# A change to a kernel

A Trainium2 kernel in Tile. Each change is traced through the code before it is run; then its result is given, and at the end why.

## The inputs

From the reference program:

~~~python
D_MODEL = 1024
BATCH = 1
SEQ = 256
DEPTH = 2
GRID_W = 64
CTX_LEN = 256
N_MIXERS = 2
RET_HEADS = 4
RET_QK_DIM = D_MODEL // RET_HEADS
RET_V_DIM = 2 * D_MODEL // RET_HEADS
RET_CHUNK = 128
NAT_HEAD_DIM = 32
NAT_HEADS = D_MODEL // NAT_HEAD_DIM
NAT_WIN_ROWS = 8
NAT_WIN_COLS = 16
MLP_HIDDEN = 4 * D_MODEL
ROPE_BASE = 10000.0
LN_EPS = 1e-5
DN_ALPHA = (2.0 * DEPTH) ** 0.25
DN_BETA = (8.0 * DEPTH) ** -0.25
N_RET_LAYERS = (DEPTH + 1) // 2
N_NAT_LAYERS = DEPTH // 2
kernel_name = 'hybrid_retention_natten_dit'
_drawn_inputs = setup_inputs
def setup_inputs(seed: int = 0) -> dict:
    key = jax.random.key(seed)
    ks = jax.random.split(key, 17)
    f32 = jnp.float32
    def nrm(k, shape, scale):
        return jax.random.normal(k, shape, f32) * scale
    qk_w = RET_HEADS * RET_QK_DIM
    v_w = RET_HEADS * RET_V_DIM
    base_decay = jnp.log(-jnp.log(1.0 - 2.0 ** (-5.0 - jnp.arange(RET_HEADS, dtype=f32))))
    return {
        'x': nrm(ks[0], (BATCH, SEQ, D_MODEL), 1.0),
        'c': nrm(ks[1], (BATCH, D_MODEL), 1.0),
        'ctx': nrm(ks[2], (BATCH, CTX_LEN, D_MODEL), 1.0),
        'c_ctx': nrm(ks[3], (D_MODEL,), 1.0),
        'ada_w': nrm(ks[4], (DEPTH, D_MODEL, 6 * D_MODEL), 0.5 * D_MODEL ** -0.5),
        'ada_b': nrm(ks[5], (DEPTH, 6 * D_MODEL), 0.02),
        'ret_w_in': nrm(ks[6], (N_RET_LAYERS, D_MODEL, 2 * qk_w + 2 * v_w), D_MODEL ** -0.5),
        'ret_w_o': nrm(ks[7], (N_RET_LAYERS, v_w, D_MODEL), DN_BETA * v_w ** -0.5),
        'ret_decay': base_decay + nrm(ks[8], (N_RET_LAYERS, 2, RET_HEADS), 0.1),
        'nat_w_in': nrm(ks[9], (N_NAT_LAYERS, D_MODEL, 3 * D_MODEL), D_MODEL ** -0.5),
        'nat_w_o': nrm(ks[10], (N_NAT_LAYERS, D_MODEL, D_MODEL), DN_BETA * D_MODEL ** -0.5),
        'nat_rpb': nrm(ks[11], (N_NAT_LAYERS, NAT_HEADS, 2 * NAT_WIN_ROWS - 1, 2 * NAT_WIN_COLS - 1), 0.1),
        'mlp_w1': nrm(ks[12], (DEPTH, D_MODEL, MLP_HIDDEN), D_MODEL ** -0.5),
        'mlp_w2': nrm(ks[13], (DEPTH, MLP_HIDDEN, D_MODEL), DN_BETA * MLP_HIDDEN ** -0.5),
        'ln_g': 1.0 + nrm(ks[14], (DEPTH, 2, D_MODEL), 0.02),
        'ln_b': nrm(ks[15], (DEPTH, 2, D_MODEL), 0.02),
    }
def setup_inputs(seed=0):
    import zlib
    import numpy as np
    out = dict(_drawn_inputs(seed))
    spreads = {}
    factors = {'ada_b': 3.274, 'nat_rpb': 64.0}
    for name, (base, spread) in spreads.items():
        noise = np.random.default_rng([zlib.crc32(name.encode()), seed]).standard_normal(out[name].shape)
        drawn = base * np.exp(spread * noise) if base else spread * noise
        out[name] = jnp.asarray(drawn.astype(out[name].dtype))
    for name, factor in factors.items():
        out[name] = (out[name] * factor).astype(out[name].dtype)
    return out
~~~

## The kernel

This version passes the check below. Parts that the changes do not touch are left out, as marked.

~~~python
import math
from contextlib import ExitStack
import numpy as np
import concourse.bass as bass
import concourse.tile as tile
from concourse import mybir
from concourse._compat import with_exitstack
F32 = mybir.dt.float32
F32R = mybir.dt.float32r
AF = mybir.ActivationFunctionType
ALU = mybir.AluOpType
PSUM = bass.MemoryType.PSUM
DRAM = bass.MemoryType.DRAM
P = 128
D = 1024
KC = D // P
NT = 512
NLAT = 256
GRID_W = 64
RH = 4
DK = 256
DV = 512
NH = 32
HD = 32
HID = 4096
EPS = 1e-5
ALPHA = (2.0 * 2) ** 0.25
BIG = 1.0e30
CONST_COLS = {}
def make_consts():
    f = np.float32
    parts = []
    def add(name, a):
        off = sum(p.shape[1] for p in parts)
        CONST_COLS[name] = (off, a.shape[1])
        parts.append(a.astype(f))
# ... lines 37 to 46 left out
    inside = (kc[None, :] >= cs[:, None]) & (kc[None, :] < cs[:, None] + 16)
    add("wmask", np.where(inside, 0.0, BIG))
    inv = f(1.0) / (f(10000.0) ** (np.arange(0, 128, 2, dtype=f) / f(128.0)))
    row = np.arange(NLAT // GRID_W).astype(f)
    col = np.arange(GRID_W).astype(f)
    inv2 = inv[p % 64]
    for nm, ax in (("row", row), ("col", col)):
        ang = (ax[None, :] * inv2[:, None]).astype(f)
        add("cos" + nm, np.cos(ang))
        sg = np.where(p < 64, 1.0, -1.0)[:, None]
        add("sin" + nm, np.sin(ang) * sg)
    base = np.concatenate(parts, axis=1)
    d = (np.arange(384)[None, :] - 128 - p[:, None]).astype(f)
    return np.ascontiguousarray(base, dtype=f), np.ascontiguousarray(d)
CONSTS, DIST = make_consts()
class InOrder:
    def __init__(self, tc, engine, on):
        self.tc, self.engine, self.on = tc, engine, on
    def __getattr__(self, name):
        f = getattr(self.engine, name)
        def call(*args, **kwargs):
            r = f(*args, **kwargs)
            return self.tc.keep_in_program_order(r) if self.on else r
        return call
PIN = {"sync"}
# ... lines 72 to 94 left out
):
    nc = tc.nc
    pe, act, dve, pool, sp = (
        InOrder(tc, getattr(nc, e), e in PIN)
        for e in ("tensor", "scalar", "vector", "gpsimd", "sync")
    )
    ec = ctx.enter_context
    WB = 5
    cpool = ec(tc.tile_pool(name="cpool", bufs=1))
    rawp = ec(tc.tile_pool(name="rawp", bufs=4))
    hip = ec(tc.tile_pool(name="hip", bufs=WB))
    lop = ec(tc.tile_pool(name="lop", bufs=WB))
    smp = ec(tc.tile_pool(name="smp", bufs=4))
    scp = ec(tc.tile_pool(name="scp", bufs=8))
    arena = ec(tc.tile_pool(name="arena", bufs=1))
    dram = ec(tc.tile_pool(name="dram", bufs=1, space=DRAM))
    psp = ec(tc.tile_pool(name="psp", bufs=8, space=PSUM))
    uid = [0]
    def nm(s):
        uid[0] += 1
        return f"{s}_{uid[0]}"
    def bank(s="ps"):
        return psp.tile([P, 512], F32, tag="ps", name=nm(s))
    def slot(i, shape, dt, s):
        return arena.tile(shape, dt, tag=f"s{i}", name=nm(s))
    def scr(s, dt=F32):
        return scp.tile([P, 512], dt, tag="scr", name=nm(s))
    def tsl(t):
        return slice(t * P, (t + 1) * P)
    def split(raw_ap, hi_ap, lo_ap, eng=None):
        act.copy(out=hi_ap, in_=raw_ap)
        (eng or dve).tensor_sub(out=lo_ap, in0=raw_ap, in1=hi_ap.bitcast(F32))
    def mm3(o, a, b, start, stop):
        (ah, al), (bh, bl) = a, b
        pe.matmul(o, lhsT=ah, rhs=bh, start=start, stop=False)
        pe.matmul(o, lhsT=ah, rhs=bl, start=False, stop=False)
        pe.matmul(o, lhsT=al, rhs=bh, start=False, stop=stop)
    specs = []
    def w_rows(wt, r0, nr, c0, ncol):
        specs.append((wt[r0 : r0 + nr, c0 : c0 + ncol], nr // P, ncol))
    WI, WO = ret_w_in[0], ret_w_o[0]
# ... lines 136 to 152 left out
    def spec_w1(l, f0):
        for u in range(2):
            w_rows(mlp_w1[l], 512 * u, 512, f0, 256)
    for hf in range(2):
        for fp in range(8):
            spec_w1(0, hf * 2048 + fp * 256)
        for half in range(2):
            for u in range(8):
                w_rows(mlp_w2[0], hf * 2048 + u * 256, 256, half * 512, 512)
    NW, NWO = nat_w_in[0], nat_w_o[0]
    def spec_nq(base, gp):
        for u in range(2):
            w_rows(NW, 512 * u, 512, base + gp * 256, 256)
    def spec_nv(half):
        for u in range(4):
            w_rows(NW, 256 * u, 256, 2 * D + half * 512, 512)
    for kind, i in (
        ("q", 0), ("q", 1), ("q", 2), ("k", 0), ("v", 0), ("k", 1), ("k", 2), ("v", 1), ("q", 3), ("k", 3)
    ):
        if kind == "v":
            spec_nv(i)
        else:
            spec_nq(D if kind == "k" else 0, i)
    for u in range(4):
        for half in range(2):
# ... lines 178 to 185 left out
    def take(n, ahead=WB):
        first = taken[0]
        while len(units) < min(first + max(n, ahead), len(specs)):
            src, k, ncol = specs[len(units)]
            raw = rawp.tile([P, k, ncol], F32, tag="raw", name=nm("raw"))
            sp.dma_start(out=raw[:], in_=src.rearrange("(k p) n -> p k n", p=P))
            hi = hip.tile([P, k, ncol], F32R, tag="hi", name=nm("hi"))
            lo = lop.tile([P, k, ncol], F32R, tag="lo", name=nm("lo"))
            split(raw[:], hi[:], lo[:])
            units.append((hi, lo))
        taken[0] = first + n
        return units[first : first + n]
    cst = cpool.tile([P, CONSTS.shape[1]], F32, tag="cst", name="cst")
    crow = cpool.tile([96, P], F32, tag="crow", name="crow")
    sp.dma_start(out=crow[0:8, :], in_=c.rearrange("a (k p) -> (a k) p", p=P))
    act.dma_start(out=crow[8:16, :], in_=c_ctx.rearrange("(k p) -> k p", p=P))
    sp.dma_start(out=cst[:], in_=consts)
    act.dma_start(out=crow[16:48, :], in_=ln_g.rearrange("l i (k p) -> (l i k) p", p=P))
    act.dma_start(out=crow[48:80, :], in_=ln_b.rearrange("l i (k p) -> (l i k) p", p=P))
    def cv(name, p0=0, p1=P):
        o, w = CONST_COLS[name]
        return cst[p0:p1, o : o + w]
    ident = cv("ident")
    lnT = cpool.tile([P, 2, 2, 2, KC], F32, tag="lnT", name="lnT")
    cT = cpool.tile([P, KC, 16, 2], F32, tag="cT", name="cT")
    scol = cpool.tile([P, 2, KC], F32, tag="scol", name="scol")
    pc = bank("pc")
    pe.transpose(pc[:, 0:80], crow[0:80, :], ident[0:80, 0:80])
    act.activation(out=scol[:].rearrange("p a k -> p (a k)"), in_=pc[:, 0:16], func=AF.Silu)
    for t in range(2):
        dve.tensor_copy(
            out=cT[:, :, :, t], in_=scol[:, t, :].unsqueeze(2).broadcast_to([P, KC, 16])
        )
    dve.tensor_copy(out=lnT[:].rearrange("p a b c k -> p (a b c k)"), in_=pc[:, 16:80])
    lns = dram.tile([64, P], F32, tag="lns", name="lns")
    lsc = scr("lsc")
    pool.tensor_scalar_mul(out=lsc[0:80, :P], in0=crow[0:80, :], scalar1=ALPHA)
    act.dma_start(out=lns[:], in_=lsc[16:80, :P])
    mhalf = cpool.tile([P, 1], F32, tag="mhalf", name="mhalf")
    dve.memset(mhalf[:], -0.5)
    RR = [cpool.tile([P, 2, D], F32, tag=f"R{t}", name=f"R{t}") for t in range(2)]
    R = [RR[t // 2][:, t % 2, :] for t in range(4)]
    NRPB = NH * 15 * 31
    rpb_copies = dram.tile([64, NRPB], F32, tag="rpbc", name="rpb_copies")
    rpb_base = rpb_copies[:]
    mods = {}
    grow = {}
    for l in range(2):
        for w in range(2):
            mods[l, w] = cpool.tile([P, 2, KC, 2], F32, tag=f"mod{l}{w}", name=f"mod{l}{w}")
            grow[l, w] = dram.tile([2, D], F32, tag=f"grow{l}{w}", name=f"grow{l}{w}")
    def ada_load(l, k, offs):
        raw = rawp.tile([P, 2, 512], F32, tag="raw", name=nm("rawa"))
        w_ap = ada_w[l]
        sp.dma_start(
            out=raw[:],
            in_=bass.AP(
                w_ap.tensor,
                w_ap.offset + k * P * 6 * D + offs[0],
                [[6 * D, P], [offs[1] - offs[0], 2], [1, 512]],
            ),
        )
        return raw
    def ada_quarter_load(i, ss):
        raws = []
        for kh in range(2):
            raw = slot(ss[kh], [P, 2, 4, 256], F32, "rawq")
            for s in range(2):
                w_ap = ada_w[0][512 * kh : 512 * kh + 512, s * D + 256 * i : s * D + 256 * i + 256]
                sp.dma_start(out=raw[:, s], in_=w_ap.rearrange("(k p) n -> p k n", p=P))
            raws.append(raw)
        return raws
    def ada_bias(l, offs, nb):
        brow = smp.tile([P, 256], F32, tag="brow", name=nm("brow"), bufs=1)
        ab = ada_b[l]
        for i in range(2):
            sp.dma_start(
                out=brow[64 * i : 64 * i + 64, :nb],
                in_=bass.AP(ab.tensor, ab.offset + offs[i], [[nb, 2], [0, 32], [1, nb]]),
            )
        return brow
    def ada_mm(pr, k, nb, rhs):
        lhsT = cT[:, k, :, :].rearrange("p a t -> p (a t)")
        for j in range(4):
            pe.matmul(
                pr[32 * j : 32 * j + 32, 0:nb],
                lhsT=lhsT,
                rhs=rhs(j),
                start=(k == 0),
                stop=(k == KC - 1),
                tile_position=(0, 32 * j),
            )
    def ada_columns(l, w, pr, brow, nb, c0):
        ni = nb // P
        row = smp.tile([P, 256], F32, tag="row", name=nm("row"), bufs=1)
        dve.tensor_add(out=row[:, :nb], in0=pr[:, 0:nb], in1=brow[:, :nb])
        for i in range(ni):
            pe.matmul(
                pr[:, 256 + 8 * i : 264 + 8 * i],
                lhsT=row[:, i * P : (i + 1) * P],
                rhs=cv("sel"),
                start=True,
                stop=True,
            )
        m = mods[l, w]
        for s in range(2):
            src = pr[:, 256 : 256 + 8 * ni].rearrange("p (i s j t) -> p s j i t", i=ni, s=2, j=2)[:, s]
            dst = m[:, s, c0 : c0 + 2 * ni, :].rearrange("p (j i) t -> p j i t", i=ni)
            dve.tensor_scalar_add(out=dst, in0=src, scalar1=float(s))
    def bg_stream():
        plan = []
        for l, w, part in (
            [(0, 0, 2), (0, 1, 0), (0, 1, 1), (0, 1, 2)]
            + [(1, 0, 0), (1, 0, 1), (1, 0, 2), (1, 1, 0), (1, 1, 1), (1, 1, 2)]
        ):
            sh, sc, g = 3 * w * D, (3 * w + 1) * D, (3 * w + 2) * D
            offs = (sh + 512 * part, sc + 512 * part) if part < 2 else (g, g + 512)
            for k in range(KC):
                plan.append((l, w, part, offs, k))
        nxt = ada_load(plan[0][0], plan[0][4], plan[0][3])
        yield
        for n, (l, w, part, offs, k) in enumerate(plan):
            raw = nxt
            if n + 1 < len(plan):
                nl, _, _, noffs, nk = plan[n + 1]
                nxt = ada_load(nl, nk, noffs)
            if k == 0:
                brow = ada_bias(l, offs, 256)
                pr = bank("pada")
            ada_mm(pr, k, 256, lambda j: raw[:, j // 2, (j % 2) * 256 : (j % 2 + 1) * 256])
            if k == KC - 1:
                if part < 2:
                    ada_columns(l, w, pr, brow, 256, 4 * part)
                else:
                    row = smp.tile([P, 256], F32, tag="row", name=nm("row"), bufs=1)
                    dve.tensor_add(out=row[:], in0=pr[:, 0:256], in1=brow[:])
                    for j in range(4):
                        act.dma_start(
                            out=grow[l, w][:, 256 * j : 256 * j + 256], in_=row[32 * j : 32 * j + 2, :]
                        )
            yield
    bgs = bg_stream()
    bg_done = [0]
    def bg(n=1):
        for _ in range(n):
            bg_done[0] += 1
            next(bgs, None)
    def bg_until(n):
        while bg_done[0] < n:
            bg()
    def load_gate(l, w, nt=2):
        G = cpool.tile([P, 2, D], F32, tag="G", name=nm("G"))
        gt = grow[l, w]
        for t in range(nt):
            act.dma_start(out=G[:, t, :], in_=gt[t : t + 1, :].broadcast_to([P, D]))
        return G
    hTh = cpool.tile([P, KC, NT], F32R, tag="hTh", name="hTh")
    hTl = cpool.tile([P, KC, NT], F32R, tag="hTl", name="hTl")
    def hs(k, a, b):
        return hTh[:, k, a:b], hTl[:, k, a:b]
    def modulate(src, t, A, B, quick=False):
        pts = []
        for half in range(2):
            pt = bank("pt")
            for i in range(4):
                pe.transpose(pt[:, tsl(i)], src[:, tsl(4 * half + i)], ident)
            pts.append(pt)
        for half in range(2):
            pt = pts[half]
            tmp = scr("aff")
            for i in range(4):
                k = 4 * half + i
                a, b = A[:, k, t // 2 : t // 2 + 1], B[:, k, t // 2 : t // 2 + 1]
                if i % 2 == 0:
                    dve.tensor_scalar(
                        out=tmp[:, tsl(i)], in0=pt[:, tsl(i)], scalar1=a, scalar2=b, op0=ALU.mult, op1=ALU.add
                    )
                else:
                    act.activation(
                        out=tmp[:, tsl(i)], in_=pt[:, tsl(i)], func=AF.Identity, scale=a, bias=b
                    )
            ks = slice(4 * half, 4 * half + 4)
            split(
                tmp[:].rearrange("p (k t) -> p k t", k=4), hTh[:, ks, tsl(t)], hTl[:, ks, tsl(t)],
                pool if t % 2 == 0 and not quick else dve,
            )
    def fold(l_ln, i_ln, l, w):
        AB = smp.tile([P, 2, KC, 2], F32, tag="AB", name=nm("AB"), bufs=1)
        m = mods[l, w]
        g = lnT[:, 0, l_ln, i_ln, :].unsqueeze(2).broadcast_to([P, KC, 2])
        b = lnT[:, 1, l_ln, i_ln, :].unsqueeze(2).broadcast_to([P, KC, 2])
        pool.tensor_mul(out=AB[:, 0], in0=m[:, 1], in1=g)
        pool.tensor_mul(out=AB[:, 1], in0=m[:, 1], in1=b)
        pool.tensor_add(out=AB[:, 1], in0=AB[:, 1], in1=m[:, 0])
        return AB[:, 0], AB[:, 1]
    def ln_tiles(gb, l, i, scaled=True):
        for a in range(2):
            if scaled:
                r = ((a * 2 + l) * 2 + i) * KC
                src = lns[r : r + KC, :].rearrange("(o k) p -> o (k p)", o=1)
            else:
                src = (ln_g, ln_b)[a][l, i : i + 1, :]
            sp.dma_start(out=gb[:, a, :], in_=src.broadcast_to([P, D]))
    def rstd_of(mv):
        r = smp.tile([P, 1], F32, tag="rstd", name=nm("rstd"))
        pool.tensor_scalar_add(out=r[:], in0=mv[:, 1:2], scalar1=EPS)
        pool.tensor_tensor(out=r[:], in0=r[:], in1=mhalf[:], op=ALU.pow)
        return r
    stats = {}
    def stat(t, half):
        if half == 0:
            stats[t] = smp.tile([P, 2, 6], F32, tag="st", name=nm("st"))
        dve.bn_stats(out=stats[t][:, half, :], in_=R[t][:, half * 512 : (half + 1) * 512])
    def normalize(t, xn, quick=False):
        mv = smp.tile([P, 2], F32, tag="mv", name=nm("mv"))
        dve.bn_aggr(out=mv[:], in_=stats[t][:])
        r = rstd_of(mv)
        if quick:
            for half in range(2):
                sl = slice(half * 512, (half + 1) * 512)
                dve.tensor_scalar(
                    out=xn[:, sl], in0=R[t][:, sl], scalar1=mv[:, 0:1], scalar2=r[:],
                    op0=ALU.subtract, op1=ALU.mult,
                )
            return
        nmr = smp.tile([P, 1], F32, tag="nmr", name=nm("nmr"))
        dve.tensor_scalar(
            out=nmr[:], in0=mv[:, 0:1], scalar1=r[:], scalar2=-1.0, op0=ALU.mult, op1=ALU.mult
        )
        act.activation(out=xn, in_=R[t], func=AF.Identity, scale=r[:], bias=nmr[:])
    def residual(t, xn, gb):
        pool.on = True
        pool.tensor_mul(out=R[t], in0=xn, in1=gb[:, 0, :])
        pool.tensor_add(out=R[t], in0=R[t], in1=gb[:, 1, :])
        pool.on = False
    def accumulate(ps, t, half, G, fast=False):
        sl = slice(half * 512, (half + 1) * 512)
        tmp = scr("acc")
        dve.tensor_mul(out=tmp[:], in0=ps[:], in1=G[:, t // 2, sl])
        eng = dve if fast else pool
        eng.tensor_add(out=R[t][:, sl], in0=R[t][:, sl], in1=tmp[:])
    S_TH, S_TL, S_VH, S_VL, S_GS, S_SH, S_SL, S_T0, S_T1 = range(9)
    pq = [bank("pq") for _ in range(2)]
    pv = [bank("pv") for _ in range(4)]
    AQ = ((S_GS, S_SH), (S_SL, S_VH))
    def quarter_loads(i):
        raws = ada_quarter_load(i, AQ[i % 2])
        for a, src in enumerate((x, ctx_in)):
            cols = slice(256 * i, 256 * i + 256)
            sp.dma_start(out=RR[a][:, :, cols], in_=src[0][:, cols].rearrange("(t p) c -> p t c", p=P))
        return raws
    def quarter_ada(pr, raws, kh):
        for k in range(4 * kh, 4 * kh + 4):
            ada_mm(pr, k, P, lambda j: raws[kh][:, j // 2, k - 4 * kh, (j % 2) * P : (j % 2 + 1) * P])
    strips = [slot(S_T0 + i, [P, 2, 2, 384], F32, "strips") for i in range(2)]
    def strip(h):
        return strips[h // 2][:, h % 2]
    def strip_tables():
        lgn = cpool.tile([P, 2, 8], F32, tag="lgn", name="lgn")
# ... lines 445 to 447 left out
        act.activation(out=lgn[:, 0], in_=lgn[:, 0], func=AF.Exp)
        pool.tensor_scalar_mul(out=lgn[:, 0], in0=lgn[:, 0], scalar1=-1.0)
        pool.tensor_scalar_mul(out=lgn[:, 1], in0=lgn[:, 0], scalar1=256.0)
        lgm = cpool.tile([P, 4], F32, tag="lgm", name="lgm")
        pool.tensor_scalar_mul(out=lgm[:], in0=lgn[:, 0, 4:8], scalar1=-1.0)
        dt = slot(S_VL, [P, 5, 384], F32, "dt")
        sp.dma_start(out=dt[:, 0], in_=dist)
        pool.tensor_scalar_max(out=dt[:, 1], in0=dt[:, 0], scalar1=0.0)
        for i, op in ((2, ALU.min), (3, ALU.is_ge), (4, ALU.is_le)):
            pool.tensor_scalar(
                out=dt[:, i], in0=dt[:, 0], scalar1=0.0, scalar2=-1.0 if i == 2 else 1.0 / 16.0,
                op0=op, op1=ALU.mult,
            )
        return lgn, lgm, dt
# ... lines 462 to 477 left out
    for j in range(4):
# ... lines 479 to 485 left out
        )
    pr = bank("pada")
    for kh in range(2):
        quarter_ada(pr, raws, kh)
    for i in range(4):
        ada_columns(0, 0, pr, brows[:, i], P, 2 * i)
        wq = take(1, 2)[0]
        wv = take(1, 1 if i < 3 else WB)[0]
        if i < 3:
            raws = quarter_loads(i + 1)
# ... lines 496 to 498 left out
        for k in (2 * i, 2 * i + 1):
            pt = bank("pt")
            for t in range(4):
                pe.transpose(pt[:, tsl(t)], R[t][:, tsl(k)], ident)
            tmp = scr("aff")
            dve.tensor_scalar(
                out=tmp[:, :NLAT], in0=pt[:, :NLAT], scalar1=m[:, 1, k, 0:1], scalar2=m[:, 0, k, 0:1],
                op0=ALU.mult, op1=ALU.add,
            )
            act.activation(
# ... lines 509 to 511 left out
        for kk in range(2):
            k = 2 * i + kk
            wh, wl = wq
            for dc in range(2):
                mm3(pq[dc][:], (wh[:, kk, tsl(dc)], wl[:, kk, tsl(dc)]), hs(k, 0, NT), k == 0, k == KC - 1)
            wh, wl = wv
            for t in range(4):
                mm3(pv[t][:], hs(k, t * P, (t + 1) * P), (wh[:, kk, :], wl[:, kk, :]), k == 0, k == KC - 1)
        act.on = dve.on = True
        for h in ((), (0,), (1,), (2, 3))[i]:
            make_strip(h, *tabs)
        act.on = dve.on = False
# ... lines 524 to 529 left out
    pe.on = sp.on = False
    cosr = cv("cosrow").unsqueeze(2).broadcast_to([P, 4, 64])
    cosc = cv("coscol").unsqueeze(1).broadcast_to([P, 4, 64])
    def sin_ap(dc, p0, p1):
        if dc == 0:
            return cv("sinrow", p0, p1).unsqueeze(2).broadcast_to([64, 4, 64])
        return cv("sincol", p0, p1).unsqueeze(1).broadcast_to([64, 4, 64])
# ... lines 537 to 550 left out
    def proj_T(th, tl):
        pb = [bank("pq") for _ in range(2)]
        for u in range(2):
            ((wh, wl),) = take(1)
            for dc in range(2):
                for kk in range(4):
                    k = 4 * u + kk
                    mm3(pb[dc][:], (wh[:, kk, tsl(dc)], wl[:, kk, tsl(dc)]), hs(k, 0, NT), k == 0, k == KC - 1)
            bg()
        rotate(pb, th, tl)
    def evac_v(pv, vh, vl):
        for t in range(4):
            act.copy(out=vh[:, t, :], in_=pv[t][:])
            dve.tensor_sub(out=vl[:, t, :], in0=pv[t][:], in1=vh[:, t, :].bitcast(F32))
    G1 = None
    for h in range(RH):
# ... lines 567 to 575 left out
        else:
# ... lines 577 to 580 left out
            vh = slot(S_VH, [P, 4, DV], F32R, "vh")
            vl = slot(S_VL, [P, 4, DV], F32R, "vl")
            pv = [bank("pv") for _ in range(4)]
            for u in range(4):
                ((wh, wl),) = take(1)
                for t in range(4):
                    for kk in range(2):
                        k = 2 * u + kk
                        mm3(pv[t][:], hs(k, t * P, (t + 1) * P), (wh[:, kk, :], wl[:, kk, :]), k == 0, k == KC - 1)
                if u % 2:
                    bg()
            evac_v(pv, vh, vl)
        qh, ql, kh, kl = qkh[:, 0:2], qkl[:, 0:2], qkh[:, 2:4], qkl[:, 2:4]
        gs = slot(S_GS, [P, 4, DV], F32, "gs")
        gu = take(4)
        def gate(t):
            pg = bank("pg")
            for k in range(KC):
                wh, wl = gu[k // 2]
                mm3(pg[:], hs(k, t * P, (t + 1) * P), (wh[:, k % 2, :], wl[:, k % 2, :]), k == 0, k == KC - 1)
                if h == 0 and k == 3:
                    bg()
            return pg
        def masked_scores():
# ... lines 605 to 608 left out
            for sc in range(4):
                w = NT if sc >= 2 else NLAT
                pS = bank("pS")
                for dc in range(2):
                    mm3(
# ... lines 614 to 621 left out
                if sc >= 2:
# ... lines 623 to 626 left out
                    )
                else:
                    dve.tensor_mul(out=tmp[:, :w], in0=pS[:, :w], in1=strip(h)[:, 1, off : off + 256])
                split(tmp[:, :w], hi[:, o : o + w], lo[:, o : o + w])
# ... lines 631 to 633 left out
        if h == 0:
            pg = gate(0)
            act.activation(out=gs[:, 0, :], in_=pg[:], func=AF.Silu)
            S = masked_scores()
            bg()
            pg = gate(1)
            act.activation(out=gs[:, 1, :], in_=pg[:], func=AF.Silu)
        else:
            S = masked_scores()
            for t in range(2):
                pg = gate(t)
                act.activation(out=gs[:, t, :], in_=pg[:], func=AF.Silu)
                bg()
        ons = []
        for t in range(4):
            po = bank("po")
            scs = list(range(4)) if t < 2 else [2, 3]
            for i, sc in enumerate(scs):
                a, b = S[sc]
                mm3(po[:], (a[:, tsl(t)], b[:, tsl(t)]), (vh[:, sc, :], vl[:, sc, :]), i == 0, i == len(scs) - 1)
            bs = smp.tile([P, 6], F32, tag="st", name=nm("bs"))
            dve.bn_stats(out=bs[:], in_=po[:])
            mv = smp.tile([P, 2], F32, tag="mv", name=nm("mv"))
            dve.bn_aggr(out=mv[:], in_=bs[:])
            r = rstd_of(mv)
            on = scr("on")[:] if t < 2 else gs[:, t, :]
            dve.tensor_scalar(
                out=on, in0=po[:], scalar1=mv[:, 0:1], scalar2=r[:], op0=ALU.subtract, op1=ALU.mult
            )
            if t < 2:
                pool.tensor_mul(out=gs[:, t, :], in0=on, in1=gs[:, t, :])
        oh = slot(S_TH, [P, 4, NT], F32R, "oh")
        ol = slot(S_TL, [P, 4, NT], F32R, "ol")
        def to_oT(t):
            pT = bank("pT")
            for i in range(4):
                pe.transpose(pT[:, tsl(i)], gs[:, t, tsl(i)], ident)
            pv_ = pT[:].rearrange("p (k t) -> p k t", k=4)
            act.copy(out=oh[:, :, tsl(t)], in_=pv_)
            dve.tensor_sub(out=ol[:, :, tsl(t)], in0=pv_, in1=oh[:, :, tsl(t)].bitcast(F32))
        for t in (2, 3):
            pg = gate(t)
            sg = scr("sg")
            act.activation(out=sg[:], in_=pg[:], func=AF.Silu)
            pool.tensor_mul(out=gs[:, t, :], in0=sg[:], in1=gs[:, t, :])
            to_oT(t - 2)
            bg()
        if G1 is None:
            bg_until(9)
            G1 = load_gate(0, 0)
        def tok(t, half, us, fast=False):
            pw = bank("pw")
            for k in range(4):
                wh, wl = us[k // 2]
                mm3(pw[:], (oh[:, k, tsl(t)], ol[:, k, tsl(t)]), (wh[:, k % 2, :], wl[:, k % 2, :]), k == 0, k == 3)
            accumulate(pw, t, half, G1, fast)
        if not last:
            for half in range(2):
                us = take(2)
                for t in range(4):
                    tok(t, half, us)
                    if half == 0 and t < 2:
                        to_oT(t + 2)
                    elif t % 2 == 1:
                        bg()
        else:
            bg_until(33)
            wus = take(4)
            wus = (wus[:2], wus[2:])
            gb = slot(S_VL, [P, 2, D], F32, "gb")
            ln_tiles(gb, 0, 0)
            A, B = fold(0, 0, 0, 1)
# ... lines 706 to 720 left out
    def relu_sq(ps, sl, hh, hl):
        w = sl.stop - sl.start
        r = scr("r")
        act.activation(out=r[:, :w], in_=ps[:, sl], func=AF.Relu)
        dve.scalar_tensor_tensor(
            out=r[:, :w], in0=ps[:, sl], scalar=0.0, in1=r[:, :w], op0=ALU.max, op1=ALU.mult
        )
        split(r[:, :w], hh, hl)
    HS = [S_T0, S_T1, S_SH, S_SL, S_TH, S_TL, S_GS, S_VH]
    LAT, ALL, CTX = slice(0, NLAT), slice(0, NT), slice(NLAT, NT)
    def mm1(us, sl, pb):
        for i in range(2):
            for k in range(KC):
                wh, wl = us[k // 4]
                mm3(
                    pb[i][:, sl], (wh[:, k % 4, tsl(i)], wl[:, k % 4, tsl(i)]),
                    hs(k, sl.start, sl.stop), k == 0, k == KC - 1,
                )
    G2 = None
    rpb_flat = nat_rpb.rearrange("a h r c -> a (h r c)")
    for hf in range(2):
        hid = []
        def hslot(fp):
            return slot(HS[fp], [P, 2, 2, NT], F32R, "hid")
        def evac1(pb, sl, ht):
            for i in range(2):
                relu_sq(pb[i], sl, ht[:, i, 0, sl], ht[:, i, 1, sl])
        if hf == 0:
            us = take(4)
            pbs = [[bank("p1") for _ in range(2)] for _ in range(2)]
            hts = [hslot(fp) for fp in range(2)]
            for fp in range(2):
                mm1(us[2 * fp : 2 * fp + 2], LAT, pbs[fp])
                modulate(xns[2 + fp], 2 + fp, A, B)
                evac1(pbs[fp], LAT, hts[fp])
            for t in range(4):
                residual(t, xns[t], gb)
            for fp in range(2):
                mm1(us[2 * fp : 2 * fp + 2], CTX, pbs[fp])
                evac1(pbs[fp], CTX, hts[fp])
            hid += hts
        for fp in range(len(hid), 8):
            ht = hslot(fp)
            pb = [bank("p1") for _ in range(2)]
            us = take(2)
            mm1(us, ALL, pb)
            evac1(pb, ALL, ht)
            hid.append(ht)
            bg(2)
            if hf == 0 and fp < 6:
                ps_ = slice(16 * (fp - 2), 16 * (fp - 1))
                sp.dma_start(out=rpb_copies[ps_, :], in_=rpb_flat.broadcast_to([16, NRPB]))
        if G2 is None:
            G2 = load_gate(0, 1)
        for half in range(2):
            last = hf == 1 and half == 1
            pb = [bank("p2") for _ in range(4)]
            def mm2(t, u, un):
                wh, wl = un
                for kk in range(2):
                    k = 2 * u + kk
                    ht = hid[u]
                    mm3(
                        pb[t][:], (ht[:, kk, 0, tsl(t)], ht[:, kk, 1, tsl(t)]), (wh[:, kk, :], wl[:, kk, :]),
                        k == 0, k == 15,
                    )
            nheld = 4 if last else 0
            for u in range(8 - nheld):
                (un,) = take(1)
                for t in range(4):
                    mm2(t, u, un)
                if u % 2 and hf == 0:
                    bg()
            if not last:
                for t in range(4):
                    accumulate(pb[t], t, half, G2)
                    if hf == 1:
                        stat(t, 0)
                continue
            bg_until(57)
            held = take(4)
            gb = slot(S_VL, [P, 2, D], F32, "gb")
            ln_tiles(gb, 0, 1)
            A, B = fold(0, 1, 1, 0)
            xns = []
            for t in range(4):
                if t % 2 == 0:
                    xn2 = slot(HS[t // 2], [P, 2, D], F32, "xn")
                xns.append(xn2[:, t % 2, :])
                for i in range(4):
                    mm2(t, 4 + i, held[i])
                    if i == 1 and t >= 2:
                        modulate(xns[t - 2], t - 2, A, B)
                accumulate(pb[t], t, 1, G2, fast=True)
                stat(t, 1)
                normalize(t, xns[t])
    QS = -float(HD) ** -0.5
    ZO = 2 * 384
    wm = cv("wmask").unsqueeze(1).broadcast_to([P, 12, 64])
    qds = [dram.tile([4, 2, HD, NLAT], F32, tag=f"qd{g}", name=f"qd{g}") for g in range(8)]
    kds = [dram.tile([4, 2, HD, NT], F32, tag=f"kd{g}", name=f"kd{g}") for g in range(8)]
    N_Q, N_K0, N_K1, N_V, N_B, N_P0, N_P1 = S_GS, S_SH, S_SL, S_TH, S_TL, S_VH, S_T1
    N_OH, N_OL = S_T0, S_VL
    q3 = {}
    k3 = {}
    nq = [0]
    nus = {}
    def project(kind, g):
        w, ds = (NLAT, qds) if kind == "q" else (NT, kds)
        if g % 2 == 0:
            nus[kind] = take(2)
        us = nus[kind]
        i = g % 2
        pb = bank("pn")
        for k in range(KC):
            wh, wl = us[k // 4]
            mm3(pb[:, :w], (wh[:, k % 4, tsl(i)], wl[:, k % 4, tsl(i)]), hs(k, 0, w), k == 0, k == KC - 1)
        hi, lo = scr("nhi", F32R), scr("nlo", F32R)
        if kind == "k":
            act.copy(out=hi[:], in_=pb[:])
            dve.tensor_sub(out=lo[:], in0=pb[:], in1=hi[:].bitcast(F32))
        else:
            tmp = scr("qs")
            dve.tensor_scalar_mul(out=tmp[:, :w], in0=pb[:, :w], scalar1=QS)
# ... lines 845 to 848 left out
    def load_qk(g):
        if not q3t:
            q3t.append(slot(N_Q, [96, 2, 4, NLAT], F32R, "q3"))
        t, d = q3t[0][:, g % 2], qds[g]
        pool.dma_start(out=t[0:32], in_=d[:, 0].rearrange("h p t -> p h t"))
        pool.dma_start(out=t[32:96], in_=d[:].rearrange("h a p t -> (a p) h t"))
        q3[g] = t
        t, d = slot((N_K0, N_K1)[g % 2], [96, 4, NT], F32R, "k3"), kds[g]
        pool.dma_start(out=t[0:64], in_=d[:].rearrange("h a p t -> (a p) h t"))
        pool.dma_start(out=t[64:96], in_=d[:, 0].rearrange("h p t -> p h t"))
        k3[g] = t
    v0 = None
    def vtile(kc, half):
        if half == 0:
            return v0[:, kc, :]
        return R[2 + kc // 2][:, (kc % 2) * 512 : (kc % 2 + 1) * 512]
    vu = [None]
    def project_v(half, t):
        if t == 0:
            vu[0] = take(4)
        ps = bank("pnv")
        for k in range(KC):
            wh, wl = vu[0][k // 2]
            mm3(ps[:], hs(k, t * P, (t + 1) * P), (wh[:, k % 2, :], wl[:, k % 2, :]), k == 0, k == KC - 1)
        act.copy(out=vtile(t, half), in_=ps[:])
    def load_bias(hp):
        if not biases:
            biases["t"] = slot(N_B, [P, 2, ZO + 256], F32, "bias")
            pool.memset(biases["t"][:, :, ZO:], 0.0)
        b = biases["t"][:, hp % 2]
        for r in range(2):
# ... lines 880 to 889 left out
        bv = b[:, 0:ZO].rearrange("p (a c) -> p a c", c=64)
        pool.tensor_sub(out=bv, in0=wm, in1=bv)
        biases[hp] = b
    def bias_ap(b, j, qt):
        o = j * 384 + (2 - 2 * qt) * 64
        base = b[:, o : o + 256]
        return bass.AP(base.tensor, base.offset, [list(base.ap[0]), [ZO - o, 2], [1, 256]])
    biases, sums, Es, pts, RTs = {}, {}, {}, {}, {}
    def scores(g, jp):
        if jp == 0:
            sums[g] = (
                smp.tile([P, 2, 4], F32, tag="mn", name=nm("mn"), bufs=2),
                smp.tile([P, 2, 4], F32, tag="sums", name=nm("sums"), bufs=2),
            )
        mn, sm = sums[g]
        todo = [(j, qt, bank("pqk")) for j in (2 * jp, 2 * jp + 1) for qt in range(2)]
        for j, qt, ps in todo:
            pe.matmul(ps[:], lhsT=q3[g][:, j, tsl(qt)], rhs=k3[g][:, j, :], start=True, stop=True)
        for j, qt, ps in todo:
            s = scr("s")
            dve.tensor_tensor_reduce(
# ... lines 911 to 914 left out
                scalar=3.0e38,
                op0=ALU.add,
                op1=ALU.min,
                accum_out=mn[:, qt, j : j + 1],
# ... lines 919 to 924 left out
    def flip_E(g, jp):
        if jp == 0:
            pts[g] = [slot(i, [P, 2, 4, NLAT], F32, "pt") for i in (N_P0, N_P1)]
        for j in (2 * jp, 2 * jp + 1):
            for qt in range(2):
                pp = bank("ppt")
                for kc in range(4):
                    pe.transpose(pp[:, tsl(kc)], Es[g, qt, j][:, tsl(kc)], ident)
                dst = pts[g][j // 2][:, j % 2, :, tsl(qt)]
                srcv = pp[:].rearrange("p (k t) -> p k t", k=4)
                if qt == 0:
                    act.copy(out=dst, in_=srcv)
                else:
                    dve.tensor_copy(out=dst, in_=srcv)
    oTs = [None]
    def attend(g):
        if g == 0:
            oTs[0] = (
                slot(N_OH, [P, 8, NLAT], F32R, "oTh"),
                slot(N_OL, [P, 8, NLAT], F32R, "oTl"),
            )
        oTh, oTl = oTs[0]
        mn, sm = sums[g]
        rr = smp.tile([P, 2, 4, HD], F32, tag="rr", name=nm("rr"), bufs=1)
        dve.reciprocal(out=sm[:], in_=sm[:])
        dve.tensor_copy(out=rr[:], in_=sm[:].unsqueeze(3).broadcast_to([P, 2, 4, HD]))
        po = bank("pav")
        for qt in range(2):
            pe.transpose(po[:, NLAT + qt * P : NLAT + (qt + 1) * P], rr[:, qt].rearrange("p h d -> p (h d)"), ident)
        rt = scr("rt")
        act.copy(out=rt[:, :NLAT], in_=po[:, NLAT:])
        for kc in range(4):
            for j in range(4):
                pe.matmul(
                    po[32 * j : 32 * j + 32, :NLAT],
                    lhsT=vtile(kc, g // 4)[:, (4 * (g % 4) + j) * HD : (4 * (g % 4) + j + 1) * HD],
                    rhs=pts[g][j // 2][:, j % 2, kc, :],
                    start=(kc == 0),
                    stop=(kc == 3),
                    tile_position=(0, 32 * j),
                )
        dve.tensor_mul(out=rt[:, :NLAT], in0=po[:, :NLAT], in1=rt[:, :NLAT])
        split(rt[:, :NLAT], oTh[:, g, :], oTl[:, g, :])
# ... lines 968 to 984 left out
    def pj(kind, g):
        return lambda: project(kind, g)
    def pvf(half, t):
        return lambda: project_v(half, t)
    V0 = [pvf(0, t) for t in range(4)]
    V1 = [pvf(1, t) for t in range(4)]
    K = {g: pj("k", g) for g in range(8)}
    Q = {g: pj("q", g) for g in range(8)}
    def ada(n):
        return lambda: bg(n)
    pw = {}
    def mmo(t, half, u, un):
        wh, wl = un
        oTh, oTl = oTs[0]
        for kk in range(2):
            k = 2 * u + kk
            mm3(
                pw[t, half][:], (oTh[:, k, tsl(t)], oTl[:, k, tsl(t)]), (wh[:, kk, :], wl[:, kk, :]),
                k == 0, k == KC - 1,
            )
    def wo(u):
        def f():
            for half in range(2):
                (un,) = take(1)
                for t in range(2):
                    if u == 0:
                        pw[t, half] = bank("pnw")
                    mmo(t, half, u, un)
        return f
    def L(g):
        return lambda: load_qk(g)
    FILL = [
        ([V0[1]], [V0[2]], [V0[3]]),
        ([K[2], L(2)], [K[3], L(3)], []),
        ([K[4]], [L(4), K[5]], []),
        ([V1[0]], [V1[1], L(5)], []),
        ([V1[2]], [V1[3]], []),
        ([Q[6], K[6], L(6)], [Q[7], K[7], L(7)], []),
        ([wo(0)], [wo(1)], []),
        ([ada(4)], [wo(2)], [ada(2)]),
    ]
    V0[0]()
    for g in range(8):
        for jp in range(2):
            scores(g, jp)
            if g < 7:
                load_bias(2 * g + 2 + jp)
            for f in FILL[g][jp]:
                f()
            if jp == 0 and g:
                attend(g - 1)
        flip_E(g, 0)
        for f in FILL[g][2]:
            f()
        flip_E(g, 1)
    bg_until(74)
    attend(7)
    xn2 = slot(N_K0, [P, 2, D], F32, "xn")
    gb = slot(N_K1, [P, 2, D], F32, "gb")
    ln_tiles(gb, 1, 0)
    A, B = fold(1, 0, 1, 1)
    us = take(2)
    for t in range(2):
        for half in range(2):
            mmo(t, half, 3, us[half])
            accumulate(pw[t, half], t, half, G1, fast=True)
            stat(t, half)
        normalize(t, xn2[:, t, :], quick=True)
    bg(100)
    for t in range(2):
        modulate(xn2[:, t, :], t, A, B, quick=True)
    for t in range(2):
        residual(t, xn2[:, t, :], gb)
    G2 = load_gate(1, 1, 1)
    HS1 = [N_Q, N_V, N_B, N_P0, N_P1, N_OH, N_OL, N_K1]
    hid = []
    for f4 in range(8):
        ht = slot(HS1[f4], [P, 4, 2, NLAT], F32R, "hid1")
        for f2 in range(2):
            us = take(2)
            pb = [bank("p1") for _ in range(2)]
            mm1(us, LAT, pb)
            for i in range(2):
                relu_sq(pb[i], LAT, ht[:, 2 * f2 + i, 0, :], ht[:, 2 * f2 + i, 1, :])
        hid.append(ht)
    pb = {}
    for t in range(2):
        for half in range(2):
            pb[t, half] = bank("p2")
    def mm2b(t, half, u, un):
        wh, wl = un
        for kk in range(2):
            k = 2 * u + kk
            ht = hid[k // 4]
            mm3(
                pb[t, half][:], (ht[:, k % 4, 0, tsl(t)], ht[:, k % 4, 1, tsl(t)]), (wh[:, kk, :], wl[:, kk, :]),
                k == 0, k == 31,
            )
# ... lines 1083 to 1090 left out
    held = take(4)
    for t in range(2):
# ... lines 1093 to 1098 left out
        mv = smp.tile([P, 2], F32, tag="mv", name=nm("mv"))
        dve.bn_aggr(out=mv[:], in_=stats[t][:])
        r = rstd_of(mv)
        for half in range(2):
            sl = slice(half * 512, (half + 1) * 512)
            dve.scalar_tensor_tensor(
                out=xn[:, sl], in0=R[t][:, sl], scalar=mv[:, 0:1], in1=gb[:, 0, sl],
                op0=ALU.subtract, op1=ALU.mult,
            )
        for half in range(2):
            sl = slice(half * 512, (half + 1) * 512)
            dve.scalar_tensor_tensor(
                out=xn[:, sl], in0=xn[:, sl], scalar=r[:], in1=gb[:, 1, sl], op0=ALU.mult, op1=ALU.add
            )
            sp.dma_start(out=out[0, t * P : (t + 1) * P, sl], in_=xn[:, sl])
_INS = [
# ... lines 1115 to 1117 left out
_OUTS = [((1, 256, 1024), "float32")]
def kernel(**inputs):
# ... lines 1120 to 1128 left out
    for name, a in named:
        arrays[f"in_{name}_dram"] = a
        args.append(nc.dram_tensor(f"in_{name}_dram", a.shape, _mybir.dt.from_np(a.dtype), kind="ExternalInput").ap())
    for i, (shape, dtype) in enumerate(_OUTS):
        dt = _mybir.dt.from_np(_np.dtype(dtype))
        args.append(nc.dram_tensor(f"out_{i}_dram", shape, dt, kind="ExternalOutput").ap())
# ... lines 1135 to 1139 left out
~~~

## The check

Each version is built for the chip and then run in the instruction-level simulator with its race detector on. The run must end, and the outputs must be finite and agree with the reference within bounds. A version can fail by a data race, a semaphore race, a deadlock, NaN or inf, wrong values, a read of memory that it has not written, or a refusal by the build. The simulator fills memory that was never written with NaN and refuses most reads of bytes that still belong to an earlier tile. Tile gives a tile its slot at its first write; tiles of one tag take their slots in the order in which the code first writes them, while other ready work may be reordered; a deadlock over slots is found when the kernel is built.

## Change 1, to the kernel above

~~~diff
--- before.py
+++ after.py
@@ -228,6 +228,9 @@
     NRPB = NH * 15 * 31
     rpb_copies = dram.tile([64, NRPB], F32, tag="rpbc", name="rpb_copies")
     rpb_base = rpb_copies[:]
+    onecol = cpool.tile([P, 33], F32, tag="onecol", name="onecol")
+    pool.memset(onecol[:], 0.0)
+    pool.memset(onecol[:, 1:2], 1.0)
     mods = {}
     grow = {}
     for l in range(2):
@@ -309,10 +312,36 @@
             if n + 1 < len(plan):
                 nl, _, _, noffs, nk = plan[n + 1]
                 nxt = ada_load(nl, nk, noffs)
-            if k == 0:
-                brow = ada_bias(l, offs, 256)
-                pr = bank("pada")
-            ada_mm(pr, k, 256, lambda j: raw[:, j // 2, (j % 2) * 256 : (j % 2 + 1) * 256])
+            if l == 1 and (w, part) != (1, 2):
+                if k == 0:
+                    acc = slot(S_VL, [P, 2, D], F32, "acc")
+                flat = raw[:].rearrange("p a n -> p (a n)")
+                for t in range(2):
+                    if k == 0:
+                        dve.tensor_scalar_mul(out=acc[:, t], in0=flat, scalar1=scol[:, t, k : k + 1])
+                    else:
+                        dve.scalar_tensor_tensor(
+                            out=acc[:, t], in0=flat, scalar=scol[:, t, k : k + 1], in1=acc[:, t],
+                            op0=ALU.mult, op1=ALU.add,
+                        )
+                if k == KC - 1:
+                    brow = ada_bias(l, offs, 256)
+                    pr = bank("pada")
+                    for t in range(2):
+                        for j in range(4):
+                            pe.matmul(
+                                pr[32 * j : 32 * j + 32, 0:256],
+                                lhsT=onecol[:, 1 - t : 33 - t],
+                                rhs=acc[:, t, j * 256 : (j + 1) * 256],
+                                start=(t == 0),
+                                stop=(t == 1),
+                                tile_position=(0, 32 * j),
+                            )
+            else:
+                if k == 0:
+                    brow = ada_bias(l, offs, 256)
+                    pr = bank("pada")
+                ada_mm(pr, k, 256, lambda j: raw[:, j // 2, (j % 2) * 256 : (j % 2 + 1) * 256])
             if k == KC - 1:
                 if part < 2:
                     ada_columns(l, w, pr, brow, 256, 4 * part)
@@ -330,6 +359,9 @@
         for _ in range(n):
             bg_done[0] += 1
             next(bgs, None)
+    def bg_until_max(n):
+        if bg_done[0] < n:
+            bg()
     def bg_until(n):
         while bg_done[0] < n:
             bg()
@@ -766,7 +798,7 @@
             mm1(us, ALL, pb)
             evac1(pb, ALL, ht)
             hid.append(ht)
-            bg(2)
+            bg(1 + hf)
             if hf == 0 and fp < 6:
                 ps_ = slice(16 * (fp - 2), 16 * (fp - 1))
                 sp.dma_start(out=rpb_copies[ps_, :], in_=rpb_flat.broadcast_to([16, NRPB]))
@@ -789,15 +821,14 @@
                 (un,) = take(1)
                 for t in range(4):
                     mm2(t, u, un)
-                if u % 2 and hf == 0:
-                    bg()
+                bg_until_max(73)
             if not last:
                 for t in range(4):
                     accumulate(pb[t], t, half, G2)
                     if hf == 1:
                         stat(t, 0)
                 continue
-            bg_until(57)
+            bg_until(73)
             held = take(4)
             gb = slot(S_VL, [P, 2, D], F32, "gb")
             ln_tiles(gb, 0, 1)
@@ -1021,7 +1052,7 @@
         ([V1[2]], [V1[3]], []),
         ([Q[6], K[6], L(6)], [Q[7], K[7], L(7)], []),
         ([wo(0)], [wo(1)], []),
-        ([ada(4)], [wo(2)], [ada(2)]),
+        ([wo(2)], [ada(2)], []),
     ]
     V0[0]()
     for g in range(8):
@@ -1037,7 +1068,7 @@
         for f in FILL[g][2]:
             f()
         flip_E(g, 1)
-    bg_until(74)
+    bg(1)
     attend(7)
     xn2 = slot(N_K0, [P, 2, D], F32, "xn")
     gb = slot(N_K1, [P, 2, D], F32, "gb")
~~~

### Trace

1. The hunks, in order:
   - Hunk 1: cpool gains `onecol` [128,33] F32, written by two pool memsets (0.0 everywhere, then 1.0 in column 1).
   - Hunk 2: in `bg_stream`, layer-1 groups except (1,2) take `acc = slot(S_VL, [P, 2, D])`. DVE accumulates `raw * scol` over eight k. At k=7, eight matmuls go into a fresh `pada` bank.
   - Hunk 3: `bg_until_max(n)` makes at most one `bg()` call.
   - Hunk 4: `bg(2)` becomes `bg(1 + hf)` after each ALL pair.
   - Hunk 5: the w2 loop calls `bg_until_max(73)` at every u, and `bg_until(57)` becomes `bg_until(73)`.
   - Hunk 6: FILL[7] loses `ada(4)` and moves `wo(2)` and `ada(2)`.
   - Hunk 7: `bg_until(74)` becomes `bg(1)`.

2. `onecol` arithmetic. For t=0, `onecol[:, 1:33]` has its ones at output row 0. For t=1, `onecol[:, 0:32]` has them at output row 1. Each matmul sums acc over the 128 partitions into row 32j+t and adds zero to the other rows. The old lhsT alternated t over 32 rows (`p (a t)`), so rows 32j and 32j+1 meant t=0 and t=1. `ada_columns` multiplies by `cv("sel")`, whose construction is left out. Old rows 2..31 duplicated t and the new ones hold only bias. Does sel pick single rows or average 16? If it averages, values would be wrong. The lines are left out, so this stays open. The gate path reads `row[32 * j : 32 * j + 2]`, but the only layer-1 gate using the new path is (1,0,2), and its rows 0 and 1 are right.

3. Operands. `raw` flattens to [128,1024], and `acc[:, t]` is the same. `scol[:, t, k : k + 1]` is [P,1] F32, written by the Silu activation early on. All are SBUF operands from partition 0 and legal for DVE. Each quadrant's t=0 matmul starts and t=1 stops. The four j outputs lie in different quadrants, and the Trainium skill's PSUM page makes zero regions per bank and quadrant, so no start flag clears another group. This closes on the partition ranges `32 * j : 32 * j + 32`.

4. Where is `acc` taken? The plan has 80 entries. Call 1 only loads, and call c handles entry c-2. Layer 1 begins at entry 32, so call 34 is the first write of acc. Groups are calls 34..41, 42..49, 50..57, 58..65 and 66..73. The question is which code makes call 34, since S_VL is also `vl` and `gb`.

5. Printed `bg()` calls in the retention heads:
   - Head 0: four in `gate` (k == 3), one after the scores, two in the t=2,3 loop. `bg_until(9)` then guarantees 9. The w_o part adds 1 (half 0, t=3) and 2 (half 1, t=1 and 3), giving at least 12.
   - Heads 1 and 2: V projection 2 (u=1,3), gates 2, t=2,3 loop 2, w_o 3, so 9 each without `proj_T`. That gives 21, then 30.
   - Head 3: V projection 32, gates 34, t=2,3 loop 36.
   
   So the old `bg_until(33)` in the last head is already exceeded, and layer 1 starts inside the retention on any count.

6. `proj_T` adds 2 per call. Its call sites are in left-out lines, but the shape `qkh[:, 0:2]`, `qkh[:, 2:4]` suggests q and k for each later head and k alone for head 0. The 7 printed calls of head 0 plus 2 make exactly the 9 in `bg_until(9)`, which supports that reading. The counts are then 12 after head 0, 25 after head 1 and 38 after head 2.

7. Run with those counts. In head 2, the V projection ends at 31, gates reach 33, and the t=2 trip makes call 34. Head 2's `vl` readers, the `po` matmuls, are already emitted, so the first acc can take S_VL. Its group ends at call 41, inside head 3's q/k projections, and is read by its matmuls there. That group closes. Call 42 opens the second acc in the same slot. The V projection makes calls 43 and 44 (k=1 and 2).

8. Next comes `vl = slot(S_VL, ...)`, whose first write is in `evac_v(pv, vh, vl)`: `dve.tensor_sub(out=vl[:, t, :], ...)`. The slot belongs to the second acc until call 49, because k=3..7 and the eight matmuls still use it. Calls 45 and 46 are in the gates, 47 and 48 in the t=2,3 loop, and 49 comes later still, in the MLP unless left-out lines call it.

9. Can the rest of acc be scheduled ahead of `vl`? Its last reader is the matmul into `pr = bank("pada")`, tag "ps" with 8 bufs. Tiles of one tag are first written in code order. Before that bank stand head 3's four `po` banks, whose first write is `mm3(po[:], ..., (vh[:, sc, :], vl[:, sc, :]), ...)`. So `po` needs `vl`, `vl` needs the release of acc, acc needs the matmul in `pada`, and `pada` must be first written after `po`. The cycle closes, and reordering other ready work does not cut it.

10. Does the finding depend on step 6? On the printed minimum, call 34 falls in head 3's gate loop, with `vl` live and its `po` readers still to come. That acc group then lasts to call 41. `gb = slot(S_VL, ...)` is taken in between and waits for acc, while `bg(1)` calls in the MLP come after `residual(t, xns[t], gb)`. Whether that closes a cycle needs left-out lines 706 to 720. In both counts groups straddle a foreign S_VL tile.

11. Remaining places. From `bg_until(73)` at least all layer-1 groups but the last gate are done, before `gb` of the second norm and before N_OL takes S_VL. The final gate group uses the old path, and it is complete after `bg(100)` at the latest, before `load_gate(1, 1, 1)`. `bg(1)` does not threaten `fold(1, 0, 1, 1)`, since mods[1, 1] is finished by call 73. The tail closes on those counts.

12. Weighing: the `sel` question would give wrong values only if the kernel ran. The S_VL cycle comes first, at the build's slot allocation, on the likely call count. The forecast is a deadlock over the arena slot shared by `acc` and head 3's `vl`, with the unseen `proj_T` call sites as the main doubt.

Verdict before the run: it deadlocks (chance of passing: 12 in 100).

### Result

The version deadlocked.

~~~text
DeadlockException: Deadlock detected!
Tile G_758_4640 (needed by I-4641, InstDMACopy from kernel.py::68) is waiting for a slot of tag 'G' of pool 'cpool' (bufs=1); all of that tag's slots are held by G_167_1102.
Tile brow_778_4755 (needed by I-4756, InstDMACopy from kernel.py::68) is waiting for a slot of tag 'brow' of pool 'smp' (bufs=1); all of that tag's slots are held by brow_694_4232.
Tile vl_519_3148 (needed by I-3282, InstTensorTensor from kernel.py::68) is waiting for a slot of tag 's3' of pool 'arena' (bufs=1); all of that tag's slots are held by acc_515_3126.
Tile hi_585_3560 (needed by I-3562, InstTensorCopy from kernel.py::68) is waiting for a slot of tag 'hi' of pool 'hip' (bufs=5); all of that tag's slots are held by hi_525_3155, hi_528_3185, hi_532_3219, hi_535_3249, hi_540_3292.
Tile raw_642_3825 (needed by I-3826, InstDMACopy from kernel.py::68) is waiting for a slot of tag 'raw' of pool 'rawp' (bufs=4); all of that tag's slots are held by raw_584_3558, raw_587_3564, raw_590_3570, raw_593_3576.
Tile pg_576_3480 (needed by I-3481, InstMatmult from kernel.py::68) is waiting for a slot of tag 'ps' of pool 'psp' (bufs=8); all of that tag's slots are held by po_556_3402, po_561_3425, po_566_3448, po_570_3463, pv_520_3149, pv_521_3150, pv_522_3151, pv_523_3152.
If the tiles on a line above must be live at the same time, raise bufs= for their tag or give some of them another tag.
  line 1166, in kernel: with _tile.TileContext(nc) as tc:
~~~

## Trying a fix

Steps 7 to 9 found this: vl_519 waits for acc_515 in tag s3, and pg_576 behind po_556 to po_570 shows the PSUM side. Only group (1,0,1) straddles vl, so it alone must leave S_VL; another arena slot would probably exceed SBUF.

~~~diff
--- before.py
+++ after.py
@@ -313,5 +313,5 @@
                 nl, _, _, noffs, nk = plan[n + 1]
                 nxt = ada_load(nl, nk, noffs)
-            if l == 1 and (w, part) != (1, 2):
+            if l == 1 and (w, part) not in ((0, 1), (1, 2)):
                 if k == 0:
                     acc = slot(S_VL, [P, 2, D], F32, "acc")
~~~

Group (1,0,1), calls 42 to 49, returns to the PSUM path and claims no S_VL. Group (1,0,0) ends at call 41, before head 3's vl; the other three run from call 50, after residual has read gb, to call 73, before the next gb. The pada bank held through head 3 matches the passing kernel. The unseen sel constant remains the main risk, since a hidden average would give wrong values. Chance of passing: 83 in 100.

The patched version passed the check.

The pass confirms that taking group (1,0,1) off `S_VL` removes the deadlock at the build, and that the check then passes in the simulator; the patched version was not run on a chip. That one group returns to the tensor engine, so one of the five moved groups is given up. The claims that only (1,0,1) straddles `vl` and that another slot would exceed SBUF rest on left-out lines. No other printed place needs mending.

## Why change 1 failed

Tiles of one tag are first written in code order, as the check section says, and a held slot is not handed on, as the message shows. A tile whose last reader must wait for a later bank, while every bank is held by earlier tiles that wait for its slot, therefore cannot be released. Before the change these lines were protected because `ada_mm` summed in its own PSUM bank and used no arena slot.

On a chip. The build stops while the instructions are being ordered, so no program exists and nothing reaches a chip.

The trace in hindsight. Steps 7 to 9 decided it. Step 9 is false in one link: it quotes `mm3(po[:], ...)` as the first write and says "`po` needs `vl`". The first matmul of `mm3` reads only `vh`; `vl` enters with the second. The message lists all four `po` tiles as holding banks, with the four `pv` tiles that the `tensor_sub` into `vl` still has to read, so the block is eight full banks, not an unwritten `po`. Step 6 inferred the `proj_T` calls, whose sites are in left-out lines; `acc_515` is numbered before head 3's `vl_519`, as that count has it, so step 10's alternative count, which opens the first `acc` after that `vl`, is not the one met. Step 2's `sel` doubt is settled for the simulator: the patched version keeps `onecol` for four groups and passes.

To carry over. When a background generator starts to hold a single-buffer arena tile across several calls, count the calls at every site and check that each group opens and closes between two foreign uses of that tag, or else that nothing its remaining uses need, such as the PSUM bank of its last reader, waits for the foreign tile.
